# A change to a kernel

A Trainium2 kernel in Tile for eight cores. Each change is traced through the code before it is run; then its result is given, and at the end why.

## The inputs

From the reference program:

~~~python
D_MODEL = 2048
BATCH = 1
SEQ = 256
DEPTH = 1
CTX_LEN = 256
GRID_W = 64
Q_BLOCK = 128
ROPE_THETA = 10000.0
EPS = 1e-6
ADA_CHUNKS = 6
A_HEADS = 16
A_KV_HEADS = 4
A_HEAD_DIM = 128
B_HEADS = 8
B_HEAD_DIM = 64
B_V_DIM = 2 * B_HEAD_DIM
A_Q = A_HEADS * A_HEAD_DIM
A_KV = A_KV_HEADS * A_HEAD_DIM
B_QK = B_HEADS * 2 * B_HEAD_DIM
B_V = B_HEADS * B_V_DIM
KV_WIDTH = 2 * A_KV + B_QK + B_V
IN_WIDTH = KV_WIDTH + A_Q + B_QK + 2 * D_MODEL
D_FF = -(-8 * D_MODEL // (3 * 256)) * 256
kernel_name = "hybrid_gqa_diffattn_prefix_dit_block"
_drawn_inputs = setup_float32
def setup_float32(seed: int = 0) -> dict:
    key = jax.random.key(0)
    ks = jax.random.split(key, 24)
    f32 = jnp.float32
    L = DEPTH
    def w(k, shape, fan_in, s=1.0):
        return jax.random.normal(k, shape, f32) * (s * fan_in ** -0.5)
    def gain(k, shape):
        return 1.0 + 0.05 * jax.random.normal(k, shape, f32)
    return {
        'x': jax.random.normal(ks[0], (BATCH, SEQ, D_MODEL), f32),
        'c': jax.random.normal(ks[1], (BATCH, D_MODEL), f32),
        'ctx': jax.random.normal(ks[2], (BATCH, CTX_LEN, D_MODEL), f32),
        'c_ctx': jax.random.normal(ks[3], (D_MODEL,), f32),
        'w_ada': w(ks[4], (L, D_MODEL, ADA_CHUNKS * D_MODEL), D_MODEL, 0.5),
        'b_ada': 0.02 * jax.random.normal(ks[5], (L, ADA_CHUNKS * D_MODEL), f32),
        'norm1_g': gain(ks[6], (L, D_MODEL)),
        'w_in': w(ks[7], (L, D_MODEL, IN_WIDTH), D_MODEL),
        'q_norm_a': gain(ks[8], (L, A_HEAD_DIM)),
        'k_norm_a': gain(ks[9], (L, A_HEAD_DIM)),
        'q_norm_b': gain(ks[10], (L, B_HEAD_DIM)),
        'k_norm_b': gain(ks[11], (L, B_HEAD_DIM)),
        'lam_q1': 0.1 * jax.random.normal(ks[12], (L, B_HEAD_DIM), f32),
        'lam_k1': 0.1 * jax.random.normal(ks[13], (L, B_HEAD_DIM), f32),
        'lam_q2': 0.1 * jax.random.normal(ks[14], (L, B_HEAD_DIM), f32),
        'lam_k2': 0.1 * jax.random.normal(ks[15], (L, B_HEAD_DIM), f32),
        'subln_g': gain(ks[16], (L, B_V_DIM)),
        'w_br_a': w(ks[17], (L, A_Q, D_MODEL), A_Q),
        'w_br_b': w(ks[18], (L, B_V, D_MODEL), B_V),
        'w_out': w(ks[19], (L, D_MODEL, D_MODEL), D_MODEL),
        'norm2_g': gain(ks[20], (L, D_MODEL)),
        'w_ff_gate': w(ks[21], (L, D_MODEL, D_FF), D_MODEL),
        'w_ff_up': w(ks[22], (L, D_MODEL, D_FF), D_MODEL),
        'w_ff_down': w(ks[23], (L, D_FF, D_MODEL), D_FF),
    }
def setup_float32(seed=0):
    import zlib
    import numpy as np
    out = dict(_drawn_inputs(seed))
    spreads = {}
    factors = {'norm1_g': 8.0,
     'q_norm_a': 8.0,
     'k_norm_a': 8.0,
     'q_norm_b': 8.0,
     'k_norm_b': 8.0,
     'lam_q1': 8.0,
     'lam_k1': 4.166,
     'lam_q2': 64.0,
     'lam_k2': 8.0,
     'subln_g': 7.505,
     'norm2_g': 3.681}
    for name, (base, spread) in spreads.items():
        noise = np.random.default_rng([zlib.crc32(name.encode()), seed]).standard_normal(out[name].shape)
        drawn = base * np.exp(spread * noise) if base else spread * noise
        out[name] = __import__('jax').numpy.asarray(drawn.astype(out[name].dtype))
    for name, factor in factors.items():
        out[name] = (out[name] * factor).astype(out[name].dtype)
    return out
def setup_inputs():
    return {k: jnp.asarray(v).astype(jnp.bfloat16) for k, v in setup_float32(0).items()}
~~~

## The kernel

This version passes the check below. Parts that the changes do not touch are left out, as marked.

~~~python
import math
import numpy as np
import ml_dtypes
import concourse.bass as bass
from concourse import mybir
BF = mybir.dt.bfloat16
F32 = mybir.dt.float32
F16 = mybir.dt.float16
AF = mybir.ActivationFunctionType
ALU = mybir.AluOpType
AX = mybir.AxisListType
C8 = ("core_a", "core_b", "hbm")
EPS = 1e-6
GROUPS = [list(range(8))]
# ... lines 15 to 20 stand in the diff
        "w_ff_gate": (None, None, C8),
        "w_ff_up": (None, None, C8),
        "w_ff_down": (None, C8, None),
    }
def _rope_tables():
    def ang(hd):
        nf = hd // 4
        freqs = (10000.0 ** (-np.arange(nf, dtype=np.float32) / nf)).astype(np.float32)
        row = np.repeat(np.arange(4, dtype=np.float32), 64)
        col = np.tile(np.arange(64, dtype=np.float32), 4)
        return np.concatenate([row[:, None] * freqs, col[:, None] * freqs], axis=-1)
# ... lines 32 to 35 left out
    return np.ascontiguousarray(t.reshape(2, 128, 384).transpose(1, 0, 2))
def kernel(tc, ins, outs):
    nc = tc.nc
    V, A, P, T, S = nc.vector, nc.scalar, nc.gpsimd, nc.tensor, nc.sync
    SYNC = mybir.DependencyInfo(mybir.DependencyClass.Sync, mybir.DependencyReason.DATA)
    hist = []
    def wd(dst, src):
        d = S.dma_start(out=dst, in_=src)
        if len(hist) >= LIMIT:
            tc.add_manual_dep(d.ins, hist[-LIMIT].ins.name, SYNC, reason="bound the loads in flight")
        hist.append(d)
# ... lines 47 to 55 stand in the diff
            return psp.tile([128, 512], F32, tag="b", name=name)
        def bankb(name="pbb"):
            return psp.tile([128, 1024], BF, tag="b", name=name)
# ... lines 59 to 90 stand in the diff
            wada = ins["w_ada"][0].rearrange("(k p) c -> p k c", p=128)
            def load_ada(ch, step=4):
                w = slot()[:, 0:4096].rearrange("p (k c) -> p k c", k=16)
                for k in range(0, 16, step):
# ... lines 95 to 146 stand in the diff
                for j in range(2):
                    pm = bank()
# ... lines 149 to 193 stand in the diff
                    V.tensor_tensor(out=TA[:, rt, 0, i, :], in0=rope[:, rt, 0:128], in1=gq[:, o:o + 128], op=ALU.mult)
                    V.tensor_tensor(out=TA[:, rt, 1, i, 0:64], in0=rope[:, rt, 192:256], in1=gq[:, o + 64:o + 128], op=ALU.mult)
                    V.tensor_tensor(out=TA[:, rt, 1, i, 64:128], in0=rope[:, rt, 256:320], in1=gq[:, o:o + 64], op=ALU.mult)
                for i, o in ((0, 320), (1, 256)):
                    V.tensor_tensor(out=TB[:, rt, 0, i, :], in0=rope[:, rt, 128:192], in1=gq[:, o:o + 64], op=ALU.mult)
                    V.tensor_tensor(out=TB[:, rt, 1, i, 0:32], in0=rope[:, rt, 320:352], in1=gq[:, o + 32:o + 64], op=ALU.mult)
                    V.tensor_tensor(out=TB[:, rt, 1, i, 32:64], in0=rope[:, rt, 352:384], in1=gq[:, o:o + 32], op=ALU.mult)
            lp = cst.tile([128, 2, 64], F32, name="lp")
            V.tensor_tensor(out=lp[:], in0=lamv[:, 0:4:2, :], in1=lamv[:, 1:4:2, :], op=ALU.mult)
            ls = cst.tile([128, 2], F32, name="ls")
# ... lines 204 to 211 left out
            pB = [bank() for _ in range(2)]
            for k in range(16):
                w = wi[k // 4][:, k % 4, :]
                for rt in range(2):
                    lh = hT[:, k, 128 * rt:128 * rt + 128]
                    T.matmul(pA[rt][:, 0:384], lh, w[:, 0:384], start=(k == 0), stop=(k == 15))
                    T.matmul(pB[rt][:], lh, w[:, 384:896], start=(k == 0), stop=(k == 15))
            qk = cst.tile([128, 2, 5, 128], F16, name="qk")
            kc = cst.tile([128, 2, 2, 128], F16, name="kc")
            vv = cst.tile([128, 4, 2, 128], BF, name="vv")
# ... lines 222 to 228 stand in the diff
                ms = tmp.tile([128, 7], F32, tag="ms", name="ms")
                V.reduce_sum(ms[:, 0:3], sq[:, 0:384].rearrange("p (u d) -> p u d", u=3), axis=AX.X)
                V.reduce_sum(ms[:, 3:7], sq[:, 384:640].rearrange("p (u d) -> p u d", u=4), axis=AX.X)
# ... lines 232 to 245 stand in the diff
                V.tensor_tensor(out=t1a[:, 2, :], in0=xa[:, 2, :], in1=TA[:, rt, 0, 1, :], op=ALU.mult)
                for h in range(2):
                    lo, hi = 64 * h, 64 * h + 64
                    so, sh = 64 - 64 * h, 128 - 64 * h
                    P.tensor_tensor(out=t2a[:, 0:2, lo:hi], in0=xa[:, 0:2, so:sh], in1=TA[:, rt, 1, 0:1, lo:hi].to_broadcast([128, 2, 64]), op=ALU.mult)
                    P.tensor_tensor(out=t2a[:, 2, lo:hi], in0=xa[:, 2, so:sh], in1=TA[:, rt, 1, 1, lo:hi], op=ALU.mult)
                V.tensor_tensor(out=qk[:, rt, 0:3, :], in0=t1a, in1=t2a, op=ALU.add)
                x4 = xb.rearrange("p (u s) d -> p u s d", u=2)
                t1b = t1[:, 384:640].rearrange("p (u s d) -> p u s d", u=2, s=2)
                t2b = t2[:, 384:640].rearrange("p (u s d) -> p u s d", u=2, s=2)
                V.tensor_tensor(out=t1b, in0=x4, in1=TB[:, rt, 0, :, :].unsqueeze(2).to_broadcast([128, 2, 2, 64]), op=ALU.mult)
                for h in range(2):
                    lo, hi = 32 * h, 32 * h + 32
# ... lines 259 to 278 stand in the diff
                ms = tmp.tile([128, 3], F32, tag="msc", name="msc")
                V.reduce_sum(ms[:, 0:1], sq[:, 0:128], axis=AX.X)
                V.reduce_sum(ms[:, 1:3], sq[:, 128:256].rearrange("p (u d) -> p u d", u=2), axis=AX.X)
                V.tensor_scalar(out=ms[:], in0=ms[:], scalar1=EPS, scalar2=None, op0=ALU.add)
                rr = tmp.tile([128, 3], F32, tag="rrc", name="rrc")
                P.tensor_tensor(out=rr[:], in0=ms[:], in1=mhalf[:, 0:3], op=ALU.pow)
                V.scalar_tensor_tensor(out=kc[:, rt, 0, :], in0=pC[rt][:, 0:128], scalar=rr[:, 0:1], in1=gq[:, 128:256], op0=ALU.mult, op1=ALU.mult)
                for s in range(2):
# ... lines 287 to 293 stand in the diff
                    T.transpose(pk[:, i * 512 + rt * 128:i * 512 + rt * 128 + 128], kc[:, rt, i, :], identh[:])
                    T.transpose(pk[:, i * 512 + 256 + rt * 128:i * 512 + 384 + rt * 128], qk[:, rt, u, :], identh[:])
            V.tensor_copy(kT[:].rearrange("p a b -> p (a b)"), pk[:])
            pq = bankh()
# ... lines 298 to 314 stand in the diff
                V.tensor_scalar(out=nb[:], in0=nm[:], scalar1=scale, scalar2=None, op0=ALU.mult)
                pr = tmp.tile([128, 512], BF, tag="pr", bufs=4, name="pr")
                sm = tmp.tile([128, 1], F32, tag="sm", bufs=8, name="sm")
                A.activation(pr[:], ps[:], AF.Exp, bias=nb[:], scale=scale, accum_out=sm[:])
                rc = tmp.tile([128, 1], F32, tag="rc", bufs=8, name="rc")
                V.reciprocal(rc[:], sm[:])
                return pr, rc
            def attend(pair, vidx):
                pt = bankb("pT")
                for i, (pr, rc) in enumerate(pair):
# ... lines 325 to 335 left out
            for qt in range(2):
# ... lines 337 to 341 left out
                V.tensor_scalar(out=o0[:], in0=po[:, 0:128], scalar1=pair[0][1][:], scalar2=None, op0=ALU.mult)
                o1 = tmp.tile([128, 128], F32, tag="o1", name="o1")
                V.scalar_tensor_tensor(out=o1[:], in0=po[:, 128:256], scalar=nl[:], in1=o0[:], op0=ALU.mult, op1=ALU.add)
                so = tmp.tile([128, 1], F32, tag="so", name="so")
                oj = tmp.tile([128, 128], F32, tag="oj", name="oj")
                A.activation(oj[:], o1[:], AF.Square, scale=128 ** -0.5, accum_out=so[:])
                V.tensor_scalar(out=so[:], in0=so[:], scalar1=EPS, scalar2=None, op0=ALU.add)
                ro = tmp.tile([128, 1], F32, tag="ro", name="ro")
                P.tensor_tensor(out=ro[:], in0=so[:], in1=mhalf[:, 0:1], op=ALU.pow)
                ob = tmp.tile([128, 128], BF, tag="ob", name="ob")
                V.scalar_tensor_tensor(out=ob[:], in0=o1[:], scalar=ro[:], in1=sg[:], op0=ALU.mult, op1=ALU.mult)
                T.transpose(pob[:, 128 * qt:128 * qt + 128], ob[:], ident[:])
            V.tensor_copy(oT[:, 2, :], pob[:, 0:256])
            bcast(bufA[:, :, 2, :], oT[:, 2, :])
            poa = bankb("poa")
            for qt in range(2):
                pair = [scores(qt, 0), scores(qt, 1)]
                po = attend(pair, 0)
                for i in range(2):
                    oa = tmp.tile([128, 128], BF, tag="oa", name="oa")
                    V.tensor_scalar(out=oa[:], in0=po[:, 128 * i:128 * i + 128], scalar1=pair[i][1][:], scalar2=None, op0=ALU.mult)
# ... lines 363 to 382 stand in the diff
            V.tensor_copy(gm[:, 1, :], ad[:, 3, :, 0])
            dg = cst.tile([128, 2, 128], BF, name="dg")
            for j in range(2):
                P.tensor_scalar(out=dg[:, j, :], in0=ident[:], scalar1=gm[:, 1, j:j + 1], scalar2=None, op0=ALU.mult)
            A2 = cst.tile([128, 8, 2], F32, name="A2")
            V.scalar_tensor_tensor(out=A2[:], in0=g2[:, :, 1, :], scalar=1.0, in1=n2g.rearrange("p (r j) -> p r j", r=8), op0=ALU.add, op1=ALU.mult)
            xs = hbuf[:, 0:4128].rearrange("p (k n) -> p k n", k=16)
            V.tensor_copy(xs[:, :, 256].rearrange("p (r j) -> p r j", r=8), g2[:, :, 0, :])
            pxo = bankb()
            for j in range(2):
# ... lines 393 to 396 left out
            wbb = slot()[:, 0:2048].rearrange("p (k c) -> p k c", k=8)
            for k in range(0, 8, 4):
                wd(wbb[:, k:k + 4, :], ins["w_br_b"][0].rearrange("(k p) c -> p k c", p=128)[:, k:k + 4, :])
            wba = slot()[:, 0:4096].rearrange("p (k c) -> p k c", k=16)
            for k in range(0, 16, 4):
                wd(wba[:, k:k + 4, :], ins["w_br_a"][0].rearrange("(k p) c -> p k c", p=128)[:, k:k + 4, :])
            wot = slot()[:, 0:4096].rearrange("p (k c) -> p k c", k=16)
            for k in range(0, 16, 4):
                wd(wot[:, k:k + 4, :], ins["w_out"][0].rearrange("(k p) c -> p k c", p=128)[:, k:k + 4, :])
            mg = cst.tile([128, 2, 256], BF, name="mg")
            pbb = [bank("pbb") for _ in range(2)]
            for j in range(2):
                for r in range(8):
                    T.matmul(pbb[j][:, 0:256], wbb[:, r, 128 * j:128 * j + 128], bufA[:, r, 2, :], start=(r == 0), stop=(r == 7))
            for j in range(2):
# ... lines 412 to 419 stand in the diff
                bcast(bufB[:, j, :, :], mg[:, j, :])
            xn_ = cst.tile([128, 2, 256], BF, name="xnew")
            pw = [bank("pw") for _ in range(2)]
            for jj in range(2):
# ... lines 424 to 430 stand in the diff
                bcast(bx[:, j, :, :], xn_[:, j, :])
                A.activation(sq2[:, j, :], xn_[:, j, :], AF.Square, scale=2048 ** -0.5)
            pss = bank("pss")
            for t in range(2):
                for j in range(2):
                    T.matmul(pss[:, t:t + 1], sq2[:, j, 128 * t:128 * t + 128], ones[:, 0:1], start=(j == 0), stop=(j == 1))
            ssl = cst.tile([128, 2], F32, name="ssl")
            V.tensor_copy(ssl[:], pss[:, 0:2])
            bcast(gss[:], ssl[:])
            ss2 = cst.tile([128, 2], F32, name="ss2")
            V.reduce_sum(ss2[:], gss[:].rearrange("p r t -> p t r"), axis=AX.X)
            V.tensor_scalar(out=ss2[:], in0=ss2[:], scalar1=EPS, scalar2=None, op0=ALU.add)
            rs2 = cst.tile([128, 2], F32, name="rs2")
            P.tensor_tensor(out=rs2[:], in0=ss2[:], in1=mhalf[:, 0:2], op=ALU.pow)
# ... lines 445 to 465 stand in the diff
                    if r % 2 == 0:
# ... lines 467 to 507 stand in the diff
                for s in range(0, 8):
# ... lines 509 to 516 stand in the diff
                        A.copy(pT[:, j, s, :], pd[:, 0:256])
                bcast(bufB[:, j, :, :], pT[:, j, :, :], pat="R p S f -> S p R f", form="rearrange")
            fin = cst.tile([128, 2, 256], BF, name="fin")
            bo = bufA[:].rearrange("p r a b -> p (r a b)")[:, 0:4096].rearrange("p (t r b) -> p t r b", t=2, r=8)
            pf = [bank("pf") for _ in range(2)]
            for t in range(2):
                for j in range(2):
                    o = pf[t][:, 128 * j:128 * j + 128]
                    T.matmul(o, xn_[:, j, 128 * t:128 * t + 128], ident[:], start=True, stop=False)
                    for r in range(8):
# ... lines 527 to 533 left out
~~~

## The check

Each version is built for the chip and then run in the instruction-level simulator with its race detector on. The run must end, and the outputs must be finite and agree with the reference within bounds. A version can fail by a data race, a semaphore race, a deadlock, NaN or inf, wrong values, a read of memory that it has not written, or a refusal by the build. The simulator fills memory that was never written with NaN and refuses most reads of bytes that still belong to an earlier tile. Tile gives a tile its slot at its first write; tiles of one tag take their slots in the order in which the code first writes them, while other ready work may be reordered; a deadlock over slots is found when the kernel is built.

## Change 1, to the kernel above

~~~diff
--- before.py
+++ after.py
@@ -15,6 +15,7 @@
 LIMIT = 4
 def input_shard_spec():
     return {
+        "ctx": (None, C8, None),
         "w_br_a": (None, None, C8),
         "w_br_b": (None, None, C8),
         "w_out": (None, None, C8),
@@ -47,9 +48,10 @@
         return d
     ident_d = nc.inline_tensor(np.eye(128, dtype=np.float32).astype(ml_dtypes.bfloat16), "ident_const")
     identh_d = nc.inline_tensor(np.eye(128, dtype=np.float16), "identh_const")
+    grp_d = nc.inline_tensor(np.kron(np.eye(32, dtype=np.float32), np.ones((4, 4), dtype=np.float32)), "grp_const")
     rope_d = nc.inline_tensor(_rope_tables(), "rope_const")
     with tc.sbuf_pool(name="cst", bufs=1) as cst, \
-         tc.sbuf_pool(name="ring", bufs=9) as ring, \
+         tc.sbuf_pool(name="ring", bufs=12) as ring, \
          tc.sbuf_pool(name="tmp", bufs=2) as tmp, \
          tc.psum_pool(name="ps", bufs=8) as psp:
         def bank(name="pb"):
@@ -59,32 +61,49 @@
         def bankh(name="pbh"):
             return psp.tile([128, 1024], F16, tag="b", name=name)
         def slot():
-            return ring.tile([128, 5632], BF, tag="w", name="w")
+            return ring.tile([128, 4224], BF, tag="w", name="w")
         g1 = cst.tile([128, 8, 2, 2, 2], F32, name="g1")
         g2 = cst.tile([128, 8, 2, 2], F32, name="g2")
         gss = cst.tile([128, 8, 2], F32, name="gss")
         bufA = cst.tile([128, 8, 3, 256], BF, name="bufA")
         bufB = cst.tile([128, 2, 8, 256], BF, name="bufB")
-        with tc.collective(replica_groups=GROUPS, shared_outs=[g1[:], g2[:], gss[:], bufA[:], bufB[:]], sems=13) as cc:
+        hbuf = cst.tile([128, 8224], BF, name="hbuf")
+        hT = hbuf[:, 0:4096].bitcast(F16).rearrange("p (k n) -> p k n", k=16)
+        hcT = hbuf[:, 4096:8192].bitcast(F16).rearrange("p (k n) -> p k n", k=16)
+        cg = bufA[:].rearrange("p j r n -> p (j r n)")[:, 0:4096].bitcast(F16).rearrange("p (r k n) -> p r k n", r=8, k=16)
+        xg = bufB[:].rearrange("p j r n -> p (j r n)").bitcast(F16).rearrange("p (r k n) -> p r k n", r=8, k=16)
+        with tc.collective(replica_groups=GROUPS, shared_outs=[g1[:], g2[:], gss[:], bufA[:], bufB[:]], sems=15) as cc:
             sem = list(cc.sems)
-            def bcast(dst, src, pat="R p f -> S p R f", form="repeat"):
+            def send(dst, src, pat="R p f -> S p R f", form="repeat"):
                 s = sem.pop(0)
                 inc = cc.remote_dma_broadcast_einops(dst, src, remote_sem=s, **{form: pat})
-                cc.wait_inc(s, inc, acquire=[dst])
-            xsl = slot()
-            xt = [xsl[:, 2048 * t:2048 * t + 2048] for t in range(2)]
+                return lambda: cc.wait_inc(s, inc, acquire=[dst])
+            def bcast(*a, **k):
+                send(*a, **k)()
             sv = cst.tile([128, 128], BF, name="sv")
+            tgb = cst.tile([128, 1024], F32, name="tgb")
+            xc = tgb[:, 0:512].bitcast(BF).rearrange("p (i d) -> p i d", i=2)
+            xcn = tgb[:, 512:1024].bitcast(F16).rearrange("p (i d) -> p i d", i=2)
+            tg = tgb[:].rearrange("p (a j n) -> p a j n", a=2, j=2)
+            sq2 = cst.tile([128, 2, 256], F32, name="sq2")
+            xst = sq2[:].rearrange("p j n -> p (j n)").bitcast(F16).rearrange("p (i k n) -> p i k n", i=2, k=16)
+            scr = cst.tile([128, 2, 384], F32, name="scr")
+            act = scr[:].rearrange("p t n -> p (t n)").bitcast(BF).rearrange("p (k n) -> p k n", k=6)
+            TA = cst.tile([128, 2, 2, 2, 128], F32, name="TA")
+            wl = TA[:].rearrange("p a b c d -> p (a b c d)").bitcast(BF).rearrange("p (k g c) -> p k g c", k=16, g=2)
             A.dma_start(out=sv[0:16, :], in_=ins["c"][0].rearrange("(k p) -> k p", p=128))
             A.dma_start(out=sv[16:32, :], in_=ins["c_ctx"][:].rearrange("(k p) -> k p", p=128))
-            wd(xt[0][:], ins["x"][0, 0:128, :])
-            wd(xt[1][:], ins["x"][0, 128:256, :])
+            ident = cst.tile([128, 128], BF, name="ident")
+            S.dma_start(out=ident[:], in_=ident_d[:])
+            S.dma_start(out=xc[:, 1, :], in_=ins["ctx"][0].rearrange("n (q d) -> (n q) d", q=4))
             pid = S.partition_id()
-            ident = cst.tile([128, 128], BF, name="ident")
-            A.dma_start(out=ident[:], in_=ident_d[:])
-            identh = cst.tile([128, 128], F16, name="identh")
-            A.dma_start(out=identh[:], in_=identh_d[:])
+            S.dma_start(out=xc[:, 0, :], in_=ins["x"][0, bass.ds(pid * 32, 32), :].rearrange("n (q d) -> (n q) d", q=4))
             A.dma_start(out=sv[32:48, :], in_=ins["norm1_g"][0].rearrange("(k p) -> k p", p=128))
             A.dma_start(out=sv[48:64, :], in_=ins["norm2_g"][0].rearrange("(k p) -> k p", p=128))
+            grp = cst.tile([128, 128], F32, name="grp")
+            S.dma_start(out=grp[:], in_=grp_d[:])
+            identh = cst.tile([128, 128], F16, name="identh")
+            P.dma_start(out=identh[:], in_=identh_d[:])
             bav = ins["b_ada"][0].rearrange("(c r j q) -> c r j q", c=6, r=8, j=2)
             for j in range(2):
                 S.dma_start(out=sv[64 + 6 * j:70 + 6 * j, :], in_=bav[:, bass.ds(pid, 1), j, :].rearrange("c r q -> (c r) q"))
@@ -95,52 +114,54 @@
                     wd(w[:, k:k + step, :], wada[:, k:k + step, bass.ds(pid * 256 + 2048 * ch, 256)])
                 return w
             wa = {0: load_ada(0), 1: load_ada(1)}
-            rope = cst.tile([128, 2, 384], F32, name="rope")
-            A.dma_start(out=rope[:], in_=rope_d[:])
+            rope = scr
             gq = cst.tile([128, 512], BF, name="gq")
-            for nm, o, w_ in (("q_norm_a", 0, 128), ("k_norm_a", 128, 128), ("q_norm_b", 256, 64), ("k_norm_b", 320, 64), ("subln_g", 384, 128)):
-                A.dma_start(out=gq[:, o:o + w_], in_=ins[nm][0].partition_broadcast(128))
             lamv = cst.tile([128, 4, 64], BF, name="lamv")
-            for i, nm in enumerate(("lam_q1", "lam_k1", "lam_q2", "lam_k2")):
-                A.dma_start(out=lamv[:, i, :], in_=ins[nm][0].partition_broadcast(128))
+            def load_small():
+                P.dma_start(out=rope[:], in_=rope_d[:])
+                for nm, o, w_ in (("q_norm_a", 0, 128), ("k_norm_a", 128, 128), ("q_norm_b", 256, 64), ("k_norm_b", 320, 64), ("subln_g", 384, 128)):
+                    P.dma_start(out=gq[:, o:o + w_], in_=ins[nm][0].partition_broadcast(128))
+                for i, nm in enumerate(("lam_q1", "lam_k1", "lam_q2", "lam_k2")):
+                    P.dma_start(out=lamv[:, i, :], in_=ins[nm][0].partition_broadcast(128))
             mhalf = cst.tile([128, 16], F32, name="mhalf")
             P.memset(mhalf[:], -0.5)
             ones = cst.tile([128, 128], F32, name="ones")
             P.memset(ones[:], 1.0)
             win = ins["w_in"][0].rearrange("(k p) c -> p k c", p=128)
-            kvh = S.snap(pid // 2) if False else None
             QKV = ((0, 256, 3072, "q"), (256, 128, 0, "h"), (384, 128, 1024, "u"), (512, 128, 512, "h"),
                    (640, 128, 2048, "u"), (768, 128, 5120, "u"))
-            GT = ((896, 256, 6144, "q"), (1152, 256, 8192, "q"))
+            GT = (6144, 8192)
             def coff(base, kind):
                 if kind == "q":
                     return pid * 256 + base
                 if kind == "h":
                     return (pid >> 1) * 128 + base
                 return pid * 128 + base
-            wi = [slot().rearrange("p (k c) -> p k c", k=4) for _ in range(4)]
-            def load_win(segs):
-                for g in range(4):
-                    for o, w_, base, kind in segs:
-                        wd(wi[g][:, :, o:o + w_], win[:, 4 * g:4 * g + 4, bass.ds(coff(base, kind), w_)])
-            load_win(QKV)
-            csl = slot()
-            ct = [csl[:, 2048 * t:2048 * t + 2048] for t in range(2)]
-            for t in range(2):
-                wd(ct[t][:], ins["ctx"][0, 128 * t:128 * (t + 1), :])
-            load_win(GT)
+            wi = [slot()[:, 0:3584].rearrange("p (k c) -> p k c", k=4) for _ in range(4)]
+            for g in range(4):
+                for o, w_, base, kind in QKV:
+                    wd(wi[g][:, :, o:o + w_], win[:, 4 * g:4 * g + 4, bass.ds(coff(base, kind), w_)])
+            wgt = [slot()[:, 0:4096].rearrange("p (k c) -> p k c", k=16) for _ in range(2)]
+            for ab in range(2):
+                for k in range(0, 16, 4):
+                    wd(wgt[ab][:, k:k + 4, :], win[:, k:k + 4, bass.ds(pid * 256 + GT[ab], 256)])
             xo = cst.tile([128, 2, 256], BF, name="xo")
             wd(xo[:], ins["x"][0].rearrange("(t p) c -> p t c", p=128)[:, :, bass.ds(pid * 256, 256)])
+            for ch in range(2, 6):
+                wa[ch] = load_ada(ch)
+            svT = cst.tile([128, 76], F32, name="svT")
             pv = bankb()
-            T.transpose(pv[:, 0:76], sv[0:76, :], ident[0:76, 0:76])
-            svT = cst.tile([128, 76], F32, name="svT")
-            V.tensor_copy(svT[:], pv[:, 0:76])
+            T.transpose(pv[:, 0:32], sv[0:32, :], ident[0:32, 0:32])
+            V.tensor_copy(svT[:, 0:32], pv[:, 0:32])
             th = cst.tile([128, 32], F32, name="th")
             A.activation(th[:], svT[:, 0:32], AF.Tanh, scale=0.5)
             V.tensor_scalar(out=th[:], in0=th[:], scalar1=0.5, scalar2=0.5, op0=ALU.mult, op1=ALU.add)
             sc = cst.tile([128, 16, 2], F16, name="sc")
             V.tensor_tensor(out=sc[:].rearrange("p k c -> p c k"), in0=th[:].rearrange("p (c k) -> p c k", c=2),
                             in1=svT[:, 0:32].rearrange("p (c k) -> p c k", c=2), op=ALU.mult)
+            pv2 = bankb()
+            T.transpose(pv2[:, 0:76], sv[0:76, :], ident[0:76, 0:76])
+            V.tensor_copy(svT[:, 32:76], pv2[:, 32:76])
             n1g = svT[:, 32:48]
             n2g = svT[:, 48:64]
             def ada_mv(w, ch, out2):
@@ -149,45 +170,48 @@
                     for k in range(16):
                         T.matmul(pm[:, 0:2], w[:, k, 128 * j:128 * j + 128], sc[:, k, :], start=(k == 0), stop=(k == 15))
                     V.tensor_scalar(out=out2[j], in0=pm[:, 0:2], scalar1=svT[:, 64 + 6 * j + ch:65 + 6 * j + ch], scalar2=None, op0=ALU.add)
-            def rows_norm(tiles, nm, junk, junk2):
-                ss = cst.tile([128, 2], F32, name=f"ss{nm}")
-                A.activation(junk, tiles[0][:], AF.Square, accum_out=ss[:, 0:1])
-                V.scalar_tensor_tensor(out=junk2, in0=tiles[1][:], scalar=1.0, in1=tiles[1][:], op0=ALU.mult, op1=ALU.mult, accum_out=ss[:, 1:2])
-                V.tensor_scalar(out=ss[:], in0=ss[:], scalar1=1.0 / 2048, scalar2=EPS, op0=ALU.mult, op1=ALU.add)
-                rs = cst.tile([128, 2], F32, name=f"rs{nm}")
-                P.tensor_tensor(out=rs[:], in0=ss[:], in1=mhalf[:, 0:2], op=ALU.pow)
-                for t in range(2):
-                    V.tensor_scalar(out=tiles[t].bitcast(F16), in0=tiles[t][:], scalar1=rs[:, t:t + 1], scalar2=None, op0=ALU.mult)
-                return [tl.bitcast(F16) for tl in tiles]
-            def transp4(tiles, b):
+            ssq = cst.tile([128, 2], F32, name="ssq")
+            jk = tmp.tile([128, 640], F32, tag="f", bufs=4, name="jk")
+            jk2 = tmp.tile([128, 640], F32, tag="f", bufs=4, name="jk2")
+            V.scalar_tensor_tensor(out=jk[:, 0:512], in0=xc[:, 0, :], scalar=1.0, in1=xc[:, 0, :], op0=ALU.mult, op1=ALU.mult, accum_out=ssq[:, 0:1])
+            A.activation(jk2[:, 0:512], xc[:, 1, :], AF.Square, accum_out=ssq[:, 1:2])
+            psq = bank("psq")
+            T.matmul(psq[:, 0:2], grp[:], ssq[:], start=True, stop=True)
+            rsx = cst.tile([128, 2], F32, name="rsx")
+            V.tensor_scalar(out=rsx[:], in0=psq[:, 0:2], scalar1=1.0 / 2048, scalar2=EPS, op0=ALU.mult, op1=ALU.add)
+            P.tensor_tensor(out=rsx[:], in0=rsx[:], in1=mhalf[:, 0:2], op=ALU.pow)
+            V.tensor_scalar(out=xcn[:, 0, :], in0=xc[:, 0, :], scalar1=rsx[:, 0:1], scalar2=None, op0=ALU.mult)
+            A.activation(xcn[:, 1, :], xc[:, 1, :], AF.Copy, scale=rsx[:, 1:2])
+            for i in range(2):
                 pt = bankh()
-                for kk in range(4):
-                    for t in range(2):
-                        k = 4 * b + kk
-                        T.transpose(pt[:, kk * 256 + t * 128:kk * 256 + t * 128 + 128], tiles[t][:, 128 * k:128 * k + 128], identh[:])
-                return pt
-            hbuf = cst.tile([128, 8224], BF, name="hbuf")
-            hT = hbuf[:, 0:8192].bitcast(F16).rearrange("p (k n) -> p k n", k=16)
+                for c in range(4):
+                    T.transpose(pt[:, 128 * c:128 * c + 128], xcn[:, i, 128 * c:128 * c + 128], identh[:])
+                V.tensor_copy(xst[:, i, :, :].rearrange("p (q c) n -> p c n q", q=4), pt[:, 0:512].rearrange("p (c n q) -> p c n q", c=4, q=4))
+            wait_x = send(xg.rearrange("p r k n -> p r (k n)"), xst[:, 0, :, :].rearrange("p k n -> p (k n)"))
             A1 = cst.tile([128, 8, 2, 2], F32, name="A1")
-            def modulate(dst, src, k, cond):
-                r, j = k // 2, k % 2
-                sca, shi = A1[:, r, j, cond:cond + 1], g1[:, r, 0, j, cond:cond + 1]
-                if k % 2 == 0:
-                    V.tensor_scalar(out=dst, in0=src, scalar1=sca, scalar2=shi, op0=ALU.mult, op1=ALU.add)
-                else:
-                    A.activation(dst, src, AF.Identity, bias=shi, scale=sca)
-            xt = rows_norm(xt, "x", hbuf[:, 0:2048], hbuf[:, 2048:4096])
-            xTp = [transp4(xt, b) for b in range(4)]
+            wait_c = send(cg.rearrange("p r k n -> p r (k n)"), xst[:, 1, :, :].rearrange("p k n -> p (k n)"))
             m1 = cst.tile([128, 2, 2, 2], F32, name="m1")
             for ch in range(2):
                 ada_mv(wa[ch], ch, [m1[:, ch, j, :] for j in range(2)])
-            bcast(g1[:].rearrange("p r a b c -> p r (a b c)"), m1[:].rearrange("p a b c -> p (a b c)"))
+            wait_1 = send(g1[:].rearrange("p r a b c -> p r (a b c)"), m1[:].rearrange("p a b c -> p (a b c)"))
+            wait_x()
+            wait_1()
+            wait_c()
+            load_small()
             V.scalar_tensor_tensor(out=A1[:], in0=g1[:, :, 1, :, :], scalar=1.0,
                                    in1=n1g.rearrange("p (r j) -> p r j", r=8).unsqueeze(3).to_broadcast([128, 8, 2, 2]),
                                    op0=ALU.add, op1=ALU.mult)
-            for k in range(16):
-                modulate(hT[:, k, 0:256], xTp[k // 4][:, (k % 4) * 256:(k % 4) * 256 + 256], k, 0)
-            TA = cst.tile([128, 2, 2, 2, 128], F32, name="TA")
+            def modulate(hdst, src, cond):
+                for k in range(16):
+                    r, j = k // 2, k % 2
+                    sca, shi = A1[:, r, j, cond:cond + 1], g1[:, r, 0, j, cond:cond + 1]
+                    dst, s_ = hdst[:, k, :].rearrange("p (r n) -> p r n", r=8), src[:, :, k, :]
+                    if k % 3 != 2:
+                        V.tensor_scalar(out=dst, in0=s_, scalar1=sca, scalar2=shi, op0=ALU.mult, op1=ALU.add)
+                    else:
+                        A.activation(dst, s_, AF.Identity, bias=shi, scale=sca)
+            modulate(hT, xg, 0)
+            modulate(hcT, cg, 1)
             TB = cst.tile([128, 2, 2, 2, 64], F32, name="TB")
             for rt in range(2):
                 for i, o in ((0, 0), (1, 128)):
@@ -222,7 +246,7 @@
             for rt in range(2):
                 a3 = pA[rt][:, 0:384].rearrange("p (u d) -> p u d", u=3)
                 b2 = pB[rt][:].rearrange("p (u d) -> p u d", u=4)[:, 0:4:3, :]
-                sq = tmp.tile([128, 640], F32, tag="f", bufs=6, name="sq")[:, 0:640]
+                sq = tmp.tile([128, 640], F32, tag="f", bufs=4, name="sq")[:, 0:640]
                 A.activation(sq[:, 0:384], pA[rt][:, 0:384], AF.Square, scale=128 ** -0.5)
                 A.activation(sq[:, 384:640].rearrange("p (u d) -> p u d", u=2), b2, AF.Square, scale=64 ** -0.5)
                 A.copy(vv[:, 2 + rt, :, :], pB[rt][:, 128:384].rearrange("p (u d) -> p u d", u=2))
@@ -232,14 +256,14 @@
                 V.tensor_scalar(out=ms[:], in0=ms[:], scalar1=EPS, scalar2=None, op0=ALU.add)
                 rr = tmp.tile([128, 7], F32, tag="rr", name="rr")
                 P.tensor_tensor(out=rr[:], in0=ms[:], in1=mhalf[:, 0:7], op=ALU.pow)
-                xn = tmp.tile([128, 640], F32, tag="f", bufs=6, name="xn")[:, 0:640]
+                xn = tmp.tile([128, 640], F32, tag="f", bufs=4, name="xn")[:, 0:640]
                 xa = xn[:, 0:384].rearrange("p (u d) -> p u d", u=3)
                 xb = xn[:, 384:640].rearrange("p (u d) -> p u d", u=4)
                 V.tensor_tensor(out=xa, in0=a3, in1=rr[:, 0:3].unsqueeze(2).to_broadcast([128, 3, 128]), op=ALU.mult)
                 V.tensor_tensor(out=xb.rearrange("p (u s) d -> p u s d", u=2), in0=b2.rearrange("p u (s d) -> p u s d", s=2),
                                 in1=rr[:, 3:7].rearrange("p (u s) -> p u s", u=2).unsqueeze(3).to_broadcast([128, 2, 2, 64]), op=ALU.mult)
-                t1 = tmp.tile([128, 640], F32, tag="f", bufs=6, name="t1")[:, 0:640]
-                t2 = tmp.tile([128, 640], F32, tag="f", bufs=6, name="t2")[:, 0:640]
+                t1 = tmp.tile([128, 640], F32, tag="f", bufs=4, name="t1")[:, 0:640]
+                t2 = tmp.tile([128, 640], F32, tag="f", bufs=4, name="t2")[:, 0:640]
                 t1a = t1[:, 0:384].rearrange("p (u d) -> p u d", u=3)
                 t2a = t2[:, 0:384].rearrange("p (u d) -> p u d", u=3)
                 V.tensor_tensor(out=t1a[:, 0:2, :], in0=xa[:, 0:2, :], in1=TA[:, rt, 0, 0:1, :].to_broadcast([128, 2, 128]), op=ALU.mult)
@@ -259,20 +283,13 @@
                     so, sh = 32 - 32 * h, 64 - 32 * h
                     V.tensor_tensor(out=t2b[:, :, :, lo:hi], in0=x4[:, :, :, so:sh], in1=TB[:, rt, 1, :, lo:hi].unsqueeze(2).to_broadcast([128, 2, 2, 32]), op=ALU.mult)
                 V.tensor_tensor(out=qk[:, rt, 3:5, :].rearrange("p u (s d) -> p u s d", s=2), in0=t1b, in1=t2b, op=ALU.add)
-            jsl = slot()
-            ct = rows_norm(ct, "c", jsl[:, 0:2048], jsl[:, 2048:4096])
-            for b in range(4):
-                pt = transp4(ct, b)
-                for kk in range(4):
-                    k = 4 * b + kk
-                    modulate(hT[:, k, 256:512], pt[:, kk * 256:kk * 256 + 256], k, 1)
             pC = [bank() for _ in range(2)]
             for k in range(16):
                 w = wi[k // 4][:, k % 4, :]
                 for rt in range(2):
-                    T.matmul(pC[rt][:], hT[:, k, 256 + 128 * rt:384 + 128 * rt], w[:, 256:768], start=(k == 0), stop=(k == 15))
+                    T.matmul(pC[rt][:], hcT[:, k, 128 * rt:128 * rt + 128], w[:, 256:768], start=(k == 0), stop=(k == 15))
             for rt in range(2):
-                sq = tmp.tile([128, 640], F32, tag="f", bufs=6, name="sqc")[:, 0:256]
+                sq = tmp.tile([128, 640], F32, tag="f", bufs=4, name="sqc")[:, 0:256]
                 A.activation(sq[:, 0:128], pC[rt][:, 0:128], AF.Square, scale=128 ** -0.5)
                 A.activation(sq[:, 128:256], pC[rt][:, 128:256], AF.Square, scale=64 ** -0.5)
                 A.copy(vv[:, rt, :, :], pC[rt][:, 256:512].rearrange("p (u d) -> p u d", u=2))
@@ -287,7 +304,8 @@
                     V.scalar_tensor_tensor(out=kc[:, rt, 1, 64 * s:64 * s + 64], in0=pC[rt][:, 128 + 64 * s:192 + 64 * s], scalar=rr[:, 1 + s:2 + s],
                                            in1=gq[:, 320:384], op0=ALU.mult, op1=ALU.mult)
             kT = cst.tile([128, 2, 512], F16, name="kT")
-            qT = cst.tile([128, 3, 256], F16, name="qT")
+            qT = cst.tile([128, 4, 256], F16, name="qT")
+            P.memset(qT[:, 2:4, :], 0.0)
             pk = bankh()
             for i, u in ((0, 2), (1, 3)):
                 for rt in range(2):
@@ -298,17 +316,14 @@
             for i, u in ((0, 0), (1, 1), (2, 4)):
                 for rt in range(2):
                     T.transpose(pq[:, i * 256 + rt * 128:i * 256 + rt * 128 + 128], qk[:, rt, u, :], identh[:])
-            V.tensor_copy(qT[:].rearrange("p a b -> p (a b)"), pq[:, 0:768])
+            V.tensor_copy(qT[0:64, 2, :], pq[0:64, 512:768])
+            A.copy(qT[64:128, 3, :], pq[64:128, 512:768])
+            V.tensor_copy(qT[:, 0:2, :].rearrange("p a b -> p (a b)"), pq[:, 0:512])
             oT = cst.tile([128, 3, 256], BF, name="oT")
             def scores(qt, inst):
                 ps = bank("sc")
-                if inst < 2:
-                    T.matmul(ps[:], qT[:, inst, 128 * qt:128 * qt + 128], kT[:, 0, :], start=True, stop=True)
-                    scale = 128 ** -0.5
-                else:
-                    s = inst - 2
-                    T.matmul(ps[:], qT[64 * s:64 * s + 64, 2, 128 * qt:128 * qt + 128], kT[64 * s:64 * s + 64, 1, :], start=True, stop=True)
-                    scale = 64 ** -0.5
+                T.matmul(ps[:], qT[:, inst, 128 * qt:128 * qt + 128], kT[:, inst // 2, :], start=True, stop=True)
+                scale = 128 ** -0.5 if inst < 2 else 64 ** -0.5
                 nm = tmp.tile([128, 1], F32, tag="nm", bufs=8, name="nm")
                 V.tensor_reduce(out=nm[:], in_=ps[:], axis=AX.X, op=ALU.max, negate=True)
                 nb = tmp.tile([128, 1], F32, tag="nb", bufs=8, name="nb")
@@ -363,20 +378,17 @@
                     T.transpose(poa[:, 256 * i + 128 * qt:256 * i + 128 * qt + 128], oa[:], ident[:])
             V.tensor_copy(oT[:, 0:2, :].rearrange("p a b -> p (a b)"), poa[:, 0:512])
             bcast(bufA[:, :, 0:2, :].rearrange("p r a b -> p r (a b)"), oT[:, 0:2, :].rearrange("p a b -> p (a b)"))
-            tg = cst.tile([128, 2, 2, 256], F32, name="tg")
             for ab in range(2):
                 for j in range(2):
                     pg = bank("pg")
-                    c0 = 896 + 256 * ab + 128 * j
                     for k in range(16):
-                        T.matmul(pg[:, 0:256], wi[k // 4][:, k % 4, c0:c0 + 128], hT[:, k, 0:256], start=(k == 0), stop=(k == 15))
+                        T.matmul(pg[:, 0:256], wgt[ab][:, k, 128 * j:128 * j + 128], hT[:, k, :], start=(k == 0), stop=(k == 15))
                     A.activation(tg[:, ab, j, :], pg[:, 0:256], AF.Tanh, scale=0.5)
             m2 = cst.tile([128, 2, 2], F32, name="m2")
             gm = cst.tile([128, 2, 2], F32, name="gm")
             ad = cst.tile([128, 4, 2, 2], F32, name="ad")
             for ch in range(2, 6):
-                w = load_ada(ch)
-                ada_mv(w, ch, [ad[:, ch - 2, j, :] for j in range(2)])
+                ada_mv(wa[ch], ch, [ad[:, ch - 2, j, :] for j in range(2)])
             V.tensor_copy(m2[:], ad[:, 1:3, :, 0])
             bcast(g2[:].rearrange("p r a b -> p r (a b)"), m2[:].rearrange("p a b -> p (a b)"))
             V.tensor_scalar(out=gm[:, 0, :], in0=ad[:, 0, :, 0], scalar1=0.5, scalar2=None, op0=ALU.mult)
@@ -412,8 +424,8 @@
                 pba = bank("pba")
                 for k in range(16):
                     T.matmul(pba[:, 0:256], wba[:, k, 128 * j:128 * j + 128], bufA[:, k // 2, k % 2, :], start=(k == 0), stop=(k == 15))
-                ma = tmp.tile([128, 640], F32, tag="f", bufs=6, name="ma")[:, 0:256]
-                mb = tmp.tile([128, 640], F32, tag="f", bufs=6, name="mb")[:, 0:256]
+                ma = tmp.tile([128, 640], F32, tag="f", bufs=4, name="ma")[:, 0:256]
+                mb = tmp.tile([128, 640], F32, tag="f", bufs=4, name="mb")[:, 0:256]
                 V.scalar_tensor_tensor(out=mb[:], in0=tg[:, 1, j, :], scalar=1.0, in1=pbb[j][:, 0:256], op0=ALU.add, op1=ALU.mult)
                 V.scalar_tensor_tensor(out=ma[:], in0=tg[:, 0, j, :], scalar=1.0, in1=pba[:, 0:256], op0=ALU.add, op1=ALU.mult)
                 V.tensor_tensor(out=mg[:, j, :], in0=ma[:], in1=mb[:], op=ALU.add)
@@ -424,7 +436,6 @@
                 for j in range(2):
                     for r in range(8):
                         T.matmul(pw[j][:, 0:256], wot[:, 2 * r + jj, 128 * j:128 * j + 128], bufB[:, jj, r, :], start=(jj == 0 and r == 0), stop=(jj == 1 and r == 7))
-            sq2 = cst.tile([128, 2, 256], F32, name="sq2")
             bx = bufA[:].rearrange("p r a b -> p (r a b)")[:, 0:4096].rearrange("p (j r b) -> p j r b", j=2, r=8)
             for j in range(2):
                 V.scalar_tensor_tensor(out=xn_[:, j, :], in0=pw[j][:, 0:256], scalar=gm[:, 0, j:j + 1], in1=xoT[:, j, :], op0=ALU.mult, op1=ALU.add)
@@ -445,21 +456,24 @@
             identf = cst.tile([128, 128], F32, name="identf")
             P.tensor_copy(identf[:], ident[:])
             drs = cst.tile([128, 2, 128], F32, name="drs")
-            prs = bank("prs")
-            for t in range(2):
-                V.tensor_scalar(out=drs[:, t, :], in0=identf[:], scalar1=rs2[:, t:t + 1], scalar2=None, op0=ALU.mult)
-                T.matmul(prs[:, 128 * t:128 * t + 128], ones[:], drs[:, t, :], start=True, stop=True)
             rB = cst.tile([128, 256], F32, name="rB")
-            V.tensor_copy(rB[:], prs[:, 0:256])
-            wgu = []
+            def make_rB():
+                prs = bank("prs")
+                for t in range(2):
+                    V.tensor_scalar(out=drs[:, t, :], in0=identf[:], scalar1=rs2[:, t:t + 1], scalar2=None, op0=ALU.mult)
+                    T.matmul(prs[:, 128 * t:128 * t + 128], ones[:], drs[:, t, :], start=True, stop=True)
+                V.tensor_copy(rB[:], prs[:, 0:256])
             fg = ins["w_ff_gate"][0].rearrange("(k p) c -> p k c", p=128)
             fu = ins["w_ff_up"][0].rearrange("(k p) c -> p k c", p=128)
-            for g in range(4):
-                w = slot().rearrange("p (k c) -> p k c", k=4)
-                for k in (0, 2):
-                    wd(w[:, k:k + 2, 0:704], fg[:, 4 * g + k:4 * g + k + 2, :])
-                    wd(w[:, k:k + 2, 704:1408], fu[:, 4 * g + k:4 * g + k + 2, :])
-                wgu.append(w)
+            wgu = {}
+            for k0 in range(0, 16, 3):
+                n = min(3, 16 - k0)
+                w = slot()[:, 0:1408 * n].rearrange("p (k g c) -> p k g c", k=n, g=2)
+                for gu, f_ in enumerate((fg, fu)):
+                    wd(w[:, :, gu, :], f_[:, k0:k0 + n, :])
+                P.tensor_copy(wl[:, k0:k0 + n, :, :], w[:, :, :, 640:704])
+                for k in range(n):
+                    wgu[k0 + k] = w[:, k, :, :]
             for j in range(2):
                 for r in range(8):
                     k = 2 * r + j
@@ -467,41 +481,51 @@
                         V.tensor_scalar(out=xs[:, k, 0:256], in0=bx[:, j, r, :], scalar1=A2[:, r, j:j + 1], scalar2=None, op0=ALU.mult)
                     else:
                         A.activation(xs[:, k, 0:256], bx[:, j, r, :], AF.Copy, scale=A2[:, r, j:j + 1])
-            act = cst.tile([128, 6, 256], BF, name="act")
+            P.memset(act[64:128, 5, :], 0.0)
             korder = [2 * r for r in range(8)] + [2 * r + 1 for r in range(8)]
-            def ff_group(fts):
-                pg = {f: (bank("pgt"), bank("pup")) for f in fts}
+            def ff_mm(fts):
+                pg = {f: [bank("pgu") for _ in range(2 if f < 5 else 1)] for f in fts}
                 for half in range(2):
                     for f in fts:
-                        n = 128 if f < 5 else 64
-                        for gu in range(2):
+                        for gu, pb in enumerate(pg[f]):
                             for i in range(8):
                                 k = korder[half * 8 + i]
-                                T.matmul(pg[f][gu][0:n, 0:257], wgu[k // 4][:, k % 4, 704 * gu + 128 * f:704 * gu + 128 * f + n], xs[:, k, 0:257],
-                                         start=(half == 0 and i == 0), stop=(half == 1 and i == 7))
-                for f in fts:
+                                lh = wgu[k][:, gu, 128 * f:128 * f + 128] if f < 5 else wl[:, k, :, :].rearrange("p a b -> p (a b)")
+                                T.matmul(pb[:, 0:257], lh, xs[:, k, 0:257], start=(half == 0 and i == 0), stop=(half == 1 and i == 7))
+                return pg
+            def ff_ev(pg):
+                for f, pb in pg.items():
                     n = 128 if f < 5 else 64
-                    pgt, pup = pg[f]
+                    pgt = pb[0][0:n]
+                    pup = pb[1] if f < 5 else pb[0][64:128]
+                    rb = rB[:] if f < 5 else rB[64:128]
                     bs = tmp.tile([128, 2], F32, tag="bs", bufs=4, name="bs")
-                    V.tensor_copy(bs[0:n, 0:1], pgt[0:n, 256:257])
-                    V.tensor_copy(bs[0:n, 1:2], pup[0:n, 256:257])
-                    ta = tmp.tile([128, 640], F32, tag="f", bufs=6, name="ta")[:, 0:256]
-                    tu = tmp.tile([128, 640], F32, tag="f", bufs=6, name="tu")[:, 0:256]
-                    V.tensor_tensor(out=ta[0:n], in0=pgt[0:n, 0:256], in1=rB[0:n], op=ALU.mult)
-                    V.tensor_tensor(out=tu[0:n], in0=pup[0:n, 0:256], in1=rB[0:n], op=ALU.mult)
-                    sl = tmp.tile([128, 640], F32, tag="f", bufs=6, name="sl")[:, 0:256]
+                    V.tensor_copy(bs[0:n, 0:1], pgt[:, 256:257])
+                    V.tensor_copy(bs[0:n, 1:2], pup[:, 256:257])
+                    ta = tmp.tile([128, 640], F32, tag="f", bufs=4, name="ta")[:, 0:256]
+                    tu = tmp.tile([128, 640], F32, tag="f", bufs=4, name="tu")[:, 0:256]
+                    V.tensor_tensor(out=ta[0:n], in0=pgt[:, 0:256], in1=rB[0:n], op=ALU.mult)
+                    V.tensor_tensor(out=tu[0:n], in0=pup[:, 0:256], in1=rb, op=ALU.mult)
+                    sl = tmp.tile([128, 640], F32, tag="f", bufs=4, name="sl")[:, 0:256]
                     A.activation(sl[0:n], ta[0:n], AF.Silu, bias=bs[0:n, 0:1])
                     V.scalar_tensor_tensor(out=act[0:n, f, :], in0=tu[0:n], scalar=bs[0:n, 1:2], in1=sl[0:n], op0=ALU.add, op1=ALU.mult)
-            for fts in ((0, 1), (2, 3), (4, 5)):
-                ff_group(fts)
+            pg = ff_mm((0, 1))
+            make_rB()
+            ff_ev(pg)
+            ff_ev(ff_mm((2, 3)))
+            ff_ev(ff_mm((4, 5)))
             wdn = []
             for g in range(3):
                 w = slot()[:, 0:4096].rearrange("p (k c) -> p k c", k=2)
                 for kk in range(2):
                     k = 2 * g + kk
-                    n = 128 if k < 5 else 64
                     for h in range(2):
-                        wd(w[0:n, kk, 1024 * h:1024 * h + 1024], ins["w_ff_down"][0, 128 * k:128 * k + n, 1024 * h:1024 * h + 1024])
+                        cs_ = slice(1024 * h, 1024 * h + 1024)
+                        if k < 5:
+                            wd(w[:, kk, cs_], ins["w_ff_down"][0, 128 * k:128 * k + 128, cs_])
+                        else:
+                            wd(w[0:64, kk, cs_], ins["w_ff_down"][0, 640:704, cs_])
+                            wd(w[64:128, kk, cs_], ins["w_ff_down"][0, 576:640, cs_])
                 wdn.append(w)
             pT = hbuf[:, 4128:8224].rearrange("p (j s n) -> p j s n", j=2, s=8)
             for j in range(2):
@@ -509,8 +533,7 @@
                     pd = bank("pd")
                     d = 2 * s + j
                     for k in range(6):
-                        n = 128 if k < 5 else 64
-                        T.matmul(pd[:, 0:256], wdn[k // 2][0:n, k % 2, 128 * d:128 * d + 128], act[0:n, k, :], start=(k == 0), stop=(k == 5))
+                        T.matmul(pd[:, 0:256], wdn[k // 2][:, k % 2, 128 * d:128 * d + 128], act[:, k, :], start=(k == 0), stop=(k == 5))
                     if s % 2 == 0:
                         V.tensor_copy(pT[:, j, s, :], pd[:, 0:256])
                     else:
~~~

### Trace

1. Hunks in order.
   - `ctx` is sharded by rows, `grp_const` is added, and the ring goes from 9 slots of 5632 to 12 of 4224.
   - `hbuf` moves up and splits into `hT` and `hcT`. `cg` lies in `bufA` and `xg` in `bufB`; sems go from 13 to 15; `send` and `bcast` are split.
   - `tgb`, `sq2`, `scr` and `TA` become shared storage (`xc`/`xcn`/`tg`, `xst`, `rope`/`act`, `wl`).
   - Small loads move to P. Gate weights get two slots, and `wa[2..5]` load early.
   - `sv` is transposed twice. The norm runs on 32 rows per core and is then broadcast. `modulate` reads `xg` and `cg`.
   - `f` has 4 bufs. `qT` has four rows with zero halves.
   - The FF last tile packs gate and up, `make_rB` moves, and the down weights are padded to 128 rows.

2. Space. The ring was 9·11264 = 101,376 bytes and is now 12·8448 = 101,376. `f` loses 2·2560. `grp` and the `qT` growth add 512 each; the separate `act` and `xt`/`ct` uses go. The total shrinks.

3. Shapes of the shared views.
   - `tgb` is 1024 F32: `xc` takes 512 F32 = 1024 BF = 2·512, `xcn` the same in F16, and `tg` 2·2·256 = 1024.
   - `sq2` is 512 F32 = 1024 F16 = 2·16·32.
   - `bufB` is 4096 elements = 8·16·32, and `cg` is the first 4096 of 6144.
   - `scr` is 768 F32 = 1536 BF = 6·256. `TA` is 1024 F32 = 2048 BF = 16·2·64.
   
   Every count matches. Each view sits on one tile, so Tile's access history orders local reuse: `tg` after `xcn`, `wl` after the `TA` reads, the `act` memset after the rope reads.

4. Does the row split give the same tokens? Partition is 4n+q with 512 features each. `grp` is kron(eye 32, ones 4×4), so `psq` holds the sum over the four q of one row in all four partitions; dividing by 2048 is right.
   Transpose c gives `pt[p, 128c + 4n + q]`. It is copied through `"p (c n q) -> p c n q"` into `"p (q c) n -> p c n q"`, so k = 4q+c. Feature 512q+128c+p = 128k+p, as wanted. For q=3, c=3, k is 15. The token is 32r+n in `hdst[:, k, :].rearrange("p (r n) -> p r n", r=8)`. Values agree.

5. Who writes `sv` and `svT`? `pv` needs rows 0 to 31, loaded by the two A DMAs. `pv2` takes rows 0 to 75: 32 to 63 from the norm gains, 64 to 75 from the two `b_ada` loads. Columns 32:76 are copied before `n1g` and the biases are read. `gq`, `lamv` and `rope` are written in `load_small()`, called before the `TA` loop.

6. Semaphores. The printed calls are x, c, g1, two for `oT`, g2, two for `mg`, two for `bx`, gss and two for `pT`: 13. Two more would suit the 13-to-15 change plus the final sends, whose lines are left out. Each `send` pops its own semaphore before the deferred wait, so no two share one. All three sends precede `wait_x()`, so no core waits before it has sent.

7. Ring order. First writes: wa0, wa1, four `wi`, two `wgt`, wa2 to wa5: twelve, filling the ring. `wbb`, `wba` and `wot` then need the slots of wa0, wa1 and wi0, which are freed by early ada matmuls and by `pC`. The six `wgu` slots (k0 = 0, 3, 6, 9, 12, 15) take wi1 to wi3, wgt0, wgt1 and wa2. The three `wdn` take wa3 to wa5.
   Every release depends on loads earlier on the queue. The `LIMIT` edge points backwards. No cycle. The P copy into `wl` waits for the `wgu` loads and the earlier `TA` reads.

8. `f` with four bufs: jk, jk2, sq, xn, t1, t2. The second pair reuses jk and jk2, which are finished. In rt=1, `sq` takes the old sq, whose readers are the two sums. `ff_ev` holds three. No block.

9. PSUM in the FF: `ff_mm((0, 1))` takes four banks and `prs` one, before `ff_ev` needs `rB`. `(2, 3)` takes three and then the one freed by the copy of `prs` into `rB`. For f=5 there is one bank, with gate in rows 0:64 and up in 64:128, since `wl[:, k]` flattens to gate 64 then up 64.
   `pup = pb[0][64:128]` pairs with `rB[64:128]`, so the inputs start in one quadrant. The Vector page models a different output quadrant as a hold, not a fault. One input is PSUM, the other SBUF, so the limit of one PSUM tensor holds. `rB` is alike on all partitions.

10. Padded contraction. `act[64:128, 5, :]` is zeroed, and `w[64:128, kk]` is loaded with rows 576:640, finite. All 128 rows are written, so K=128 adds zero.

11. `qT` zero halves: `P.memset(qT[:, 2:4, :], 0.0)` precedes the V copy to rows 0:64 of index 2 and the A copy to rows 64:128 of index 3. Both read one `pq` bank, which Tile serializes. `kT[:, inst // 2]` gives 0, 0, 1, 1. Scores equal the half-row products.

12. Cross-core reuse. `xg` in `bufB` is next overwritten by a peer's `mg`. That peer needs this core's `oT`, which follows its own reads of `xg`: closed by data.
    `cg` in `bufA` is harder. A peer sends `bcast(bufA[:, :, 2, :], oT[:, 2, :])` once its own attention is done, and that has needed only x, c and g1 from this core, all sent before `modulate(hcT, cg, 1)`. Block r=0 slot 2 is elements 512 to 767, inside `cg`. So could a fast peer overwrite `cg` while it is still read?
    The printed data dependencies do not order it. The Tile description speaks of a collective's ready signals that its peers wait for; the body of `remote_dma_broadcast_einops`, which would place them, is not printed. If they follow the destination's earlier readers the write is held; if they come only on entry it is not. The Trainium skill does not say. In time, the peer must run the QKV and ctx matmuls and the B-head attention first, while this core needs only sixteen short operations.

13. Engine legality of the rest: `AF.Copy` with a per-partition scale, P tensor ops only on SBUF, F32 matmul with `grp`, F16 transposes into an F16 bank. No PSUM operand reaches P.

14. Weighing. Arithmetic, slots, banks and first writes all close. The riskiest new access is the peer write of `oT` into `bufA` over `cg`: locally `wait_inc(s, inc, acquire=[dst])` orders it, and across cores only the ready signals would. The lean is that it holds and the version passes; the alternative is a data race there.

Verdict before the run: it passes the check (chance of passing: 62 in 100).

### Result

The version failed with a data race.

~~~text
concourse.bass_interp.WorkerRaceCondition: Worker process crashed during simulation: 1 (exit code 1), 2 (exit code 1), 3 (exit code 1), 4 (exit code 1), 5 (exit code 1), 6 (exit code 1), 7 (exit code 1), 8 (exit code 1)
Worker 1 raised bass_rust.RaceCondition: Multi-core race on bufA_109: prior op issued by core 0, current op issued by core 1 (detected on core 0)
WRITE(bufA_109) without proper synchronization with prior op READ(bufA_109) which is core 0 Activation instruction #16, but this WRITE is only synchronized with core 0 Activation instructions through #7.
Prior Instruction I-363 : ACT Activation out=[dt.float16@hbuf_111_set+6144:[[8224, 128], [1, 256]]] in=[dt.float16@bufA_109_set+256:[[6144, 128], [512, 8], [1, 32]], dt.float32@g1_106_set+33:[[64, 128], [1, 1]], dt.float32@A1_249_set+17:[[32, 128], [1, 1]], 0] func=ActivationFunctionType.Identity  update:S[Activation_88]++1 layer=timed_kernel
Current Instruction I-731 :  PL RemoteDMABroadcastHostgenTriggerAnt wait:S[DVE_88]>=134 out=[dt.bfloat16@bufA_109_set+512:[[6144, 128], [768, 8], [1, 256]]] in=[dt.bfloat16@oT_612_set+512:[[768, 128], [1, 256]]] contiguous_bytes=512 remote_sem=104 remote_sem_name=collective_3_88 local_sem_update=SyncUpdate(sync_type='semaphore', id=116, ant_name='DMAHOSTGEN0_88', update_mode='sem-add-imm', update_value=16, update_reg=None) src_stride_d=0 src_stride_i=262144 src_stride_j=0 dst_stride_s=1536 dst_stride_i=262144 dst_stride_j=0 dim_i=128 dim_j=1 dst_shared=False cce=0 cce_dtype=0 replica_group_siz [cut]
Prior Instruction Traceback:
File "kernel.py", line 214, in kernel
modulate(hcT, cg, 1)
File "kernel.py", line 212, in modulate
A.activation(dst, s_, AF.Identity, bias=shi, scale=sca)
~~~

## Trying a fix

Step 12 found it: core 1's I-731 is the slot-2 `oT` push into core 0's `bufA`; I-363 is core 0's Activation #16, `modulate(hcT, cg, 1)` at k=8, offset 256, while the push knows only #7. Freeing slot 2 and holding the second `oT` send supplies the order.

~~~diff
--- before.py
+++ after.py
@@ -71,5 +71,5 @@
         hT = hbuf[:, 0:4096].bitcast(F16).rearrange("p (k n) -> p k n", k=16)
         hcT = hbuf[:, 4096:8192].bitcast(F16).rearrange("p (k n) -> p k n", k=16)
-        cg = bufA[:].rearrange("p j r n -> p (j r n)")[:, 0:4096].bitcast(F16).rearrange("p (r k n) -> p r k n", r=8, k=16)
+        cg = bufA[:].rearrange("p r a b -> p (r a b)").bitcast(F16).rearrange("p (r m) -> p r m", r=8)[:, :, 0:512].rearrange("p r (k n) -> p r k n", k=16)
         xg = bufB[:].rearrange("p j r n -> p (j r n)").bitcast(F16).rearrange("p (r k n) -> p r k n", r=8, k=16)
         with tc.collective(replica_groups=GROUPS, shared_outs=[g1[:], g2[:], gss[:], bufA[:], bufB[:]], sems=15) as cc:
@@ -78,5 +78,5 @@
                 s = sem.pop(0)
                 inc = cc.remote_dma_broadcast_einops(dst, src, remote_sem=s, **{form: pat})
-                return lambda: cc.wait_inc(s, inc, acquire=[dst])
+                return lambda **w: cc.wait_inc(s, inc, acquire=[dst], **w)
             def bcast(*a, **k):
                 send(*a, **k)()
@@ -368,5 +368,5 @@
                 T.transpose(pob[:, 128 * qt:128 * qt + 128], ob[:], ident[:])
             V.tensor_copy(oT[:, 2, :], pob[:, 0:256])
-            bcast(bufA[:, :, 2, :], oT[:, 2, :])
+            send(bufA[:, :, 2, :], oT[:, 2, :])(block_collective=True)
             poa = bankb("poa")
             for qt in range(2):
~~~

`cg` needs 16·32 = 512 elements per block, exactly slots 0 and 1, so the first `oT` push misses it. The Pool wait holds the second push until every core's slot 2 has arrived; each of those follows that core's whole `pC` and so all its `cg` reads. No space or semaphore is added, and every core sends before it waits. The strided view and a fault hidden later in the kernel remain the risks. Chance of passing: 77 in 100.

The patched version passed the check.

The run confirms that the race is gone and that no second fault hid behind it; the patched version was not run on a chip. The patch cures the fault: the first push now misses `cg`, and the Pool wait orders the second after all its reads. The hunks were not tested apart. The price is a wider order: all of the collective's later sends wait for every slot 2. `xg` in `bufB` needs no mending, as step 12 argued.

## Why change 1 failed

The rule that decides the case is that a push into a peer's buffer must be ordered after that peer's earlier reads of the same bytes, and here nothing that the pushing core waits for comes after the peer's `cg` reads. `cc.wait_inc` does not supply that order: by default it executes nothing, this core's later accesses to the acquired buffer wait, and no sender learns that a peer has finished reading. With `block_collective=True` it becomes a Pool wait that also holds the collective's later sends. Before change 1 `bufA` held no `cg`, so neither `oT` push met such a read.

Nothing printed shows harm on a chip: a peer must finish the projections and the B-head attention first, though that is timing, not an order.

The trace in hindsight. Step 12 found the pair and then let it go. It noted that "The printed data dependencies do not order it", yet leaned on unseen ready signals and on "only sixteen short operations". Elapsed time orders nothing for a race detector. Step 14 compounded this with "The lean is that it holds". Its claim that `wait_inc(s, inc, acquire=[dst])` orders the write locally is false for this pair too: the wait binds this core's later accesses, and the `cg` reads come earlier.

The printed code showed it: the core sends x, c and g1 before its `cg` reads, and sends nothing after those reads that a peer must wait for before it pushes `oT` into `bufA`.

Step 12 also passed over the second send, `bcast(bufA[:, :, 0:2, :]...)`, which lay over `cg` with no more order. The patched version still has that overlap and guards it with the blocking wait.

Step 6 treated `wait_x()` as something a core stops at; by default it holds no engine.

To carry over. When a buffer that peers write is given an earlier use, look for a message the reader sends after its last read and that the writer really waits for before its push; a declared `wait_inc` on the reader's side is no such order.
